# A change to a kernel

A Trainium2 kernel in Tile. Each change is traced through the code before it is run; then its result is given, and at the end why.

## The inputs

From the reference program:

~~~python
D_MODEL = 1024
BATCH = 1
SEQ = 256
DEPTH = 1
PLE_DIM = 256
D_FF = 2816
N_HEADS = 8
N_KV_HEADS = 2
HEAD_DIM = 64
HEADS_PER_GROUP = N_HEADS // N_KV_HEADS
NSA_WIDTH = N_HEADS * HEAD_DIM
KV_WIDTH = N_KV_HEADS * HEAD_DIM
S5_WIDTH = D_MODEL - NSA_WIDTH
S5_GROUP = 16
S5_GROUPS = S5_WIDTH // S5_GROUP
S5_STATE = 64
CMP_LEN = 32
CMP_STRIDE = 16
CMP_HIDDEN = 256
SEL_BLOCK = 64
SEL_TOPK = 16
WINDOW = 512
Q_BLOCK = 128
ROPE_THETA = 10000.0
RMS_EPS = 1e-6
NEG = -1e30
BIG = 1e9
IN_COLS = NSA_WIDTH + 6 * KV_WIDTH + 3 * N_HEADS + S5_WIDTH
DEPTH_2 = 2
CTX_LEN = 256
GRID_W = 64
N_BRANCH = 3
BRANCH_W = D_MODEL // 2
RET_HEADS = 4
RET_DK = BRANCH_W // RET_HEADS
DIFF_HEADS = 4
DIFF_DV = BRANCH_W // DIFF_HEADS
DIFF_DQK = DIFF_DV // 2
MLP_GROUPS = 4
MLP_GW = BRANCH_W // MLP_GROUPS
CHUNK = 128
RET_CHUNK = 128
ROPE_BASE = 10000.0
EPS = 1e-6
KV_SIZES = (BRANCH_W, BRANCH_W, BRANCH_W, BRANCH_W)
REST_SIZES = (BRANCH_W,) * 7 + (N_BRANCH * D_MODEL,)
def setup_inputs(seed=0):
    out = dict(first_inputs(seed))
    for name, value in second_inputs(seed + 1).items():
        if name != "x":
            out[name + "_2"] = value
    return out
def setup_inputs(seed=0):
    import zlib
    import numpy as np
    out = dict(_drawn_inputs(seed))
    spreads = {}
    factors = {'norm_mix': 3.14,
     'cmp_pe_k': 8.0,
     'cmp_pe_v': 2.784,
     's5_a_re': 8.0,
     's5_a_im': 2.718,
     's5_log_dt': 2.754,
     's5_b_re': 3.87,
     's5_b_im': 3.838,
     's5_c_re': 3.842,
     's5_c_im': 3.794,
     's5_b_glu': 8.0,
     'norm_ffn2': 2.827,
     'norm_ple': 6.127,
     'g_post_2': 2.675,
     'diff_lambda_q_2': 4.123,
     'diff_lambda_k_2': 8.0}
    for name, (base, spread) in spreads.items():
        noise = np.random.default_rng([zlib.crc32(name.encode()), seed]).standard_normal(out[name].shape)
        drawn = base * np.exp(spread * noise) if base else spread * noise
        out[name] = jnp.asarray(drawn.astype(out[name].dtype))
    for name, factor in factors.items():
        out[name] = (out[name] * factor).astype(out[name].dtype)
    return out
~~~

## The kernel

This version passes the check below. Parts that the changes do not touch are left out, as marked.

~~~python
import contextlib
import math
import numpy as np
import concourse.bacc as bacc
import concourse.bass as bass
import concourse.tile as tile
from concourse import mybir
from concourse.bass_utils import run_bass_kernel_spmd
F32 = mybir.dt.float32
F32R = mybir.dt.float32r
AF = mybir.ActivationFunctionType
ALU = mybir.AluOpType
AX = mybir.AxisListType
T = 256
D = 1024
# ... lines 16 to 34 left out
def _cst_layout():
# ... lines 36 to 41 left out
    )):
# ... lines 43 to 46 left out
        sizes.append(o)
# ... lines 48 to 107 left out
def _layout(i):
# ... lines 109 to 132 left out
    a["cb"] = np.broadcast_to(np.stack([i["c_2"][0], i["c_ctx_2"]])[None], (128, 2, D))
# ... lines 134 to 142 left out
    kc, vc, ks, vs, kw, vw = (w[:, 512 + 128 * n:640 + 128 * n] for n in range(6))
    g = w[:, 1280:1304].reshape(D, 8, 3).transpose(0, 2, 1).reshape(D, 24)
    u = w[:, 1304:1816]
    a["w_inB"] = _wb(np.concatenate([u, q, kc, ks, kw, vc], 1))
# ... lines 147 to 172 left out
    rk, rv, dk, dv, rq, rg, dq, dg, mu, mv, mg = s
    ml = w[:, :, 5632:8704]
    for l in range(2):
        a[f"wB{l}"] = _wb(np.concatenate([x[l] for x in (rk, rq, dk, dq, mu, mg)], 1))
        for nm, x in (("rk", rk), ("rv", rv), ("dv", dv), ("mv", mv), ("rg", rg), ("dg", dg)):
# ... lines 178 to 202 left out
BOFF = {"rk": 0, "rq": 4, "dk": 8, "dq": 12, "mu": 16, "mg": 20}
class Kern:
    def __init__(self, tc, nc, a, out):
        self.tc, self.nc, self.a, self.out = tc, nc, a, out
    def run(self):
        tc, nc = self.tc, self.nc
        with (
            tc.tile_pool(name="cst", bufs=1) as cst,
            tc.tile_pool(name="wr", bufs=3) as self.wr,
            tc.tile_pool(name="wh", bufs=3) as self.wh,
            tc.tile_pool(name="wl", bufs=3) as self.wl,
            tc.tile_pool(name="res", bufs=1) as self.res,
            tc.tile_pool(name="pair", bufs=1) as self.pairs,
            tc.tile_pool(name="nrm", bufs=2) as self.nrm,
            tc.tile_pool(name="cper", bufs=1) as self.cper,
            tc.tile_pool(name="dram", bufs=1, space=bass.MemoryType.DRAM) as dram,
            tc.tile_pool(name="mm", bufs=2, space=PSUM) as self.mm,
            tc.tile_pool(name="sm", bufs=2, space=PSUM) as self.sm,
            tc.tile_pool(name="ps2", bufs=2, space=PSUM) as self.ps2,
        ):
# ... lines 223 to 250 left out
            self.nrx = nrx.enter_context(tc.tile_pool(name="nrx", bufs=2, side="right"))
            with tc.tile_pool(name="s5c", bufs=1) as s5c:
                with tc.tile_pool(name="fe1", bufs=2, side="right") as fe:
# ... lines 254 to 256 left out
                ca = contextlib.ExitStack()
                self.ca = ca.enter_context(tc.tile_pool(name="ca", bufs=1, side="right"))
# ... lines 259 to 261 left out
            ca.close()
            self.every, self.half = EV_F2, H_F2
            with tc.tile_pool(name="kvp", bufs=1) as self.kvp:
                with tc.tile_pool(name="plep", bufs=1, side="right") as plep:
# ... lines 266 to 290 left out
    def split(self, src, shape, pools=None):
        nc = self.nc
        wr, wh, wl = pools or (self.wr, self.wh, self.wl)
# ... lines 294 to 298 left out
        if self.wrx and (self.nsplit % 4 == 1 if self.wx1 else self.nsplit % 5 in WX):
            wr = wh = wl = self.wrx
            xb = 1 if self.wx1 else None
        raw = wr.tile([128, 1024], F32, tag="raw", name="raw", bufs=xb)
        hi = wh.tile([128, 1024], F32R, tag="hi", name="hi", bufs=xb)
        lo = wl.tile([128, 1024], F32R, tag="lo", name="lo", bufs=xb)
        nc.sync.dma_start(raw[:, :n].rearrange(pat, **kw), src)
        nc.scalar.copy(hi[:, :n], raw[:, :n])
# ... lines 307 to 309 left out
        if cut:
            nc.gpsimd.tensor_tensor(lo[:, n - cut:n], raw[:, n - cut:n], hi[:, n - cut:n].bitcast(F32), op=ALU.subtract)
        eng.tensor_tensor(lo[:, :n - cut], raw[:, :n - cut], hi[:, :n - cut].bitcast(F32), op=ALU.subtract)
# ... lines 313 to 316 left out
        nc.tensor.matmul(ps, lh, rh, start=start, stop=False)
        nc.tensor.matmul(ps, lh, rl, start=False, stop=False)
        nc.tensor.matmul(ps, ll, rh, start=False, stop=stop)
    def tile_b(self, ps, w, pair, k0=0, first=True, last=True):
        wh, wl = w
# ... lines 322 to 326 left out
    def proj_b(self, w_ap, m0, pair, evac, alt=False):
        nk = w_ap.shape[2]
        for i in range(2):
            if alt:
                ps = self.sd("mmb").rearrange("p (a b) -> p a b", a=2)
            else:
                ps = self.mm.tile([128, 2, T], F32, tag="mm", name="mmb")
            for e in range(2):
                w = self.split(w_ap[m0 + 2 * i + e], (nk, 128))
                self.tile_b(ps[:, e, :], w, pair)
            evac(i, ps)
    def proj_a(self, w_ap, n, pair, kstep):
        ps = [self.mm.tile([128, 2, T], F32, tag="mm", name="mma").rearrange("p a b -> p (a b)") for _ in range(2)]
        xh, xl = pair
        for k0 in range(0, 8, kstep):
            kk = min(kstep, 8 - k0)
            wh, wl = self.split(w_ap[:, k0:k0 + kk, :], (kk, n))
            for t in range(2):
                for k in range(kk):
                    s = slice(t * 128, t * 128 + 128)
# ... lines 347 to 351 left out
    def new_pair(self, n, tag, pool=None):
        pool, bufs = (pool, 1) if pool and tag != "yg" else (pool or self.pairs, 1)
        return (pool.tile([128, n, T], F32R, tag=tag + "h", name=tag + "h", bufs=bufs),
                pool.tile([128, n, T], F32R, tag=tag + "l", name=tag + "l", bufs=bufs))
    def pair_from(self, pair, k, src):
        nc = self.nc
        nc.scalar.copy(pair[0][:, k, :], src)
        nc.vector.tensor_tensor(pair[1][:, k, :], src, pair[0][:, k, :].bitcast(F32), op=ALU.subtract)
    def gained(self, h, g, tag):
        nc = self.nc
        pair = self.new_pair(8, tag)
# ... lines 363 to 367 left out
    def sumsq(self, tiles, call=False, scale=None, acc=None, pre=False, first=False):
# ... lines 369 to 386 left out
        V = self.nc.vector
# ... lines 388 to 393 left out
        ps = self.sm.tile([128, 512], F32, tag="sm", name="bs")[:, :T]
        self.nc.tensor.matmul(ps, self.c("ones"), acc, start=True, stop=True)
        return ps
    def rstd(self, acc, site, eps=1e-6):
        nc = self.nc
        r = self.nrm.tile([128, T], F32, tag="rstd", name="rstd")
        if site in RT:
# ... lines 401 to 405 left out
            (nc.scalar.copy if RC else nc.vector.tensor_copy)(r, ps)
# ... lines 407 to 424 left out
    def scaled(self, h, g, r, tag, p):
        nc = self.nc
        pair = self.new_pair(8, tag)
# ... lines 428 to 434 left out
    def ffn(self, h, n, gain, l, fe, s5c=None, plep=None, rstd=None):
        nc = self.nc
        V = nc.vector
# ... lines 438 to 443 left out
        with self.tc.tile_pool(name="ffn" + n, bufs=2) as p, self.tc.tile_pool(name="fps" + n, bufs=2, space=PSUM) as fps:
            self.bg = [self.wmod(l, p, (1, 0) if l else (1,))]
            gp = {}
            def up(m):
# ... lines 448 to 463 left out
                nc.scalar.copy(gh, t)
# ... lines 465 to 487 left out
            def mid():
# ... lines 489 to 496 left out
                self.cpair1 = self.modulated(self.stream(self.ctx1), self.mods[1], 1, "A")
                for n in range(2):
                    nc.sync.dma_start(self.spill[n], self.cpair1[n].bitcast(F32))
# ... lines 500 to 506 left out
    def rope(self, p, ps, n, dst, cos, sin, half):
# ... lines 508 to 510 left out
        for a in range(128 // half):
            b = a ^ 1
            nc.scalar.copy(rot[b * half:(b + 1) * half], ps[a * half:(a + 1) * half, :n, :])
# ... lines 514 to 516 left out
    def mixer(self, h):
        with self.tc.tile_pool(name="mix", bufs=1) as p:
            return self.mixer_in(h, p)
    def mixer_in(self, h, p):
# ... lines 521 to 528 left out
        pair = self.gained(h, "mix", "A")
# ... lines 530 to 539 left out
        rp = tc.tile_pool(name="rope", bufs=2)
# ... lines 541 to 547 left out
        wB = self.a["w_inB"]
        def ev_u(i, ps):
            nc.vector.tensor_tensor(uT[:, 2 * i:2 * i + 2, :], ps, rb2, op=ALU.mult)
        self.proj_b(wB, 0, pair, ev_u, 0 in MA)
        def ev_q(i, ps):
            self.rope(rp_, ps, 2, qT[:, 2 * i:2 * i + 2, :], cosr, sinr, 32)
        self.proj_b(wB, 4, pair, ev_q, 1 in MA)
        def ev_k(i, ps):
            if i == 0:
                self.rope(rp_, ps, 2, kk[:, 0:2, :], cosr, sinr, 32)
            else:
                self.rope(rp_, ps, 1, kk[:, 2:3, :], cosr, sinr, 32)
                nc.vector.tensor_tensor(kk[:, 3, :], ps[:, 1, :], rstd, op=ALU.mult)
        self.proj_b(wB, 8, pair, ev_k, 2 in MA)
# ... lines 562 to 567 left out
        opair = self.new_pair(8, "A")
        with (
            tc.tile_pool(name="s5", bufs=2) as sp,
            tc.tile_pool(name="nsa", bufs=2) as np_,
            tc.tile_pool(name="s5p", bufs=1, space=PSUM) as self.s5p,
# ... lines 573 to 576 left out
        with tc.tile_pool(name="glu", bufs=2) as gp:
# ... lines 578 to 593 left out
    def s5_setup(self, sp, tp):
        nc, tc = self.nc, self.tc
        C = lambda nm: sp.tile([128, 16], F32, name="s5" + nm, tag="s5" + nm, bufs=1)
        V = nc.vector
# ... lines 598 to 603 left out
        are, aim = self.v("are"), self.v("aim")
# ... lines 605 to 650 left out
        for hf in range(2):
            hs = slice(8 * hf, 8 * hf + 8)
            bb = lambda z: z[:, hs, None].to_broadcast([128, 8, 32])
            tmp = tp.tile([128, T], F32, tag="t", name="ctmp").rearrange("p (a b) -> p a b", a=8)
            G.tensor_tensor(cr[:, hs, :], craws[0][:, hs, :], bb(br), op=ALU.mult)
            G.tensor_tensor(tmp, craws[1][:, hs, :], bb(bi), op=ALU.mult)
            G.tensor_tensor(cr[:, hs, :], cr[:, hs, :], tmp, op=ALU.subtract)
            tmp = tp.tile([128, T], F32, tag="t", name="ctmp").rearrange("p (a b) -> p a b", a=8)
            G.tensor_tensor(ci[:, hs, :], craws[0][:, hs, :], bb(bi), op=ALU.mult)
            G.tensor_tensor(tmp, craws[1][:, hs, :], bb(br), op=ALU.mult)
            G.tensor_tensor(ci[:, hs, :], ci[:, hs, :], tmp, op=ALU.add)
        nc.vector.tensor_scalar(ci, ci, -1.0, None, op0=ALU.mult)
        self.s5t = f, r, braw, cr, ci
    def s5(self, sp, uT):
        nc = self.nc
        V, G = nc.vector, nc.gpsimd
        tt = lambda o, x, y, op: V.tensor_tensor(o, x, y, op=op)
        f, r, braw, cr, ci = self.s5t
        for j in range(4):
            psy = self.s5p.tile([128, 512], F32, name="psy")[:, :T]
            for qq in range(4):
# ... lines 672 to 688 left out
                pb = self.s5p.tile([128, 512], F32, name="pbu").rearrange("p (a b) -> p a b", a=2)
                for ri in range(2):
                    nc.tensor.matmul(pb[:, ri, :], braw[q0:q0 + 32, j, ri, :], uT[q0:q0 + 32, j, :],
                                     start=True, stop=True, tile_position=(q0, 0))
                tt(t1, pb[:, 0, :], co, ALU.mult)
                tt(t2, pb[:, 1, :], si, ALU.mult)
                tt(t3, pb[:, 1, :], co, ALU.mult)
                tt(t4, pb[:, 0, :], si, ALU.mult)
# ... lines 697 to 700 left out
                V.tensor_tensor_scan(zr, rb, t1, 0.0, ALU.mult, ALU.add)
                V.tensor_tensor_scan(zi, rb, t3, 0.0, ALU.mult, ALU.add)
                u1, u2, u3, u4 = W("u1"), W("u2"), W("u3"), W("u4")
                tt(u1, zr, co, ALU.mult)
                tt(u2, zi, si, ALU.mult)
                tt(u3, zr, si, ALU.mult)
                tt(u4, zi, co, ALU.mult)
                G.tensor_tensor(u1, u1, u2, op=ALU.subtract)
                G.tensor_tensor(u3, u3, u4, op=ALU.add)
                nc.tensor.matmul(psy[q0:q0 + 32, :], cr[:, pr, :], u1, start=True, stop=False, tile_position=(0, q0))
                nc.tensor.matmul(psy[q0:q0 + 32, :], ci[:, pr, :], u3, start=False, stop=True, tile_position=(0, q0))
            y = W("y")
            V.scalar_tensor_tensor(y, uT[:, j, :], self.v("s5d", j), psy, op0=ALU.mult, op1=ALU.add)
            w = self.gelu2(lambda nm: W(nm), y, T)
            nc.vector.tensor_scalar(uT[:, j, :], w, 0.5, None, op0=ALU.mult)
    def glu(self, sp, yg, opair):
        nc = self.nc
        V = nc.vector
        ypair = self.new_pair(4, "yg", sp)
        for j in range(4):
            self.pair_from(ypair, j, yg[:, j, :])
        hb = sp.tile([128, 4], F32, name="hb")
        V.tensor_scalar(hb, self.v("bglu"), 0.5, None, op0=ALU.mult)
        def ev(i, ps):
            for e2 in range(2):
                m = 2 * i + e2
                t = sp.tile([128, T], F32, tag="gt", name="gt")
                nc.scalar.activation(t, ps[:, e2, :], AF.Tanh, scale=0.5, bias=hb[:, m:m + 1])
                V.scalar_tensor_tensor(t, t, 1.0, yg[:, m, :], op0=ALU.add, op1=ALU.mult)
                nc.scalar.mul(opair[0][:, 4 + m, :], t, 0.5)
                V.scalar_tensor_tensor(opair[1][:, 4 + m, :], t, 0.5, opair[0][:, 4 + m, :].bitcast(F32),
                                       op0=ALU.mult, op1=ALU.subtract)
# ... lines 733 to 739 stand in the diff
        for g in range(2):
            for rp in range(2):
                for a in range(2):
                    s = slice(64 * g, 64 * g + 64)
                    nc.vector.tensor_tensor(
                        blk[64 * rp:64 * rp + 64, 8 * a:8 * a + 8, g, :].rearrange("p b c -> p c b"),
                        v[s, a:a + 15, :, rp],
                        pe[s, rp, 8 * a:8 * a + 8][:, None, :].to_broadcast([64, 15, 8]), op=ALU.add)
# ... lines 748 to 754 stand in the diff
                nc.tensor.matmul(ps, blk[:, rr, :, :].rearrange("p a b -> p (a b)"), raw[:, r, :],
                                 start=rr == 0, stop=rr == 15)
        w = self.gelu2(lambda nm: p.tile([30, T], F32, tag=nm, name=nm, bufs=1), ps, T)
        pt = self.sm.tile([128, 512], F32, tag="sm", name="cpt")
        for m in range(2):
            nc.tensor.transpose(pt[:, 32 * m:32 * m + 30], w[:, 128 * m:128 * m + 128], self.c("ident")[:30, :30])
            hid_cb(m, pt[:, 32 * m:32 * m + 30])
    def nsa(self, p, qT, kk, vtok, gate, opair):
        nc = self.nc
        V = nc.vector
        ident = self.c("ident")
        wk2 = p.tile([128, 2, 128], F32, name="wk2", bufs=1)
        nc.sync.dma_start(wk2, self.a["wck2"])
        wv2 = p.tile([128, 2, 64], F32, name="wv2", bufs=1)
        nc.sync.dma_start(wv2, self.a["wcv2"])
        hidk = p.tile([128, 2, 30], F32, name="hidk", bufs=1)
        self.compress(p, "k", kk[:, 0, :], lambda m, w: nc.scalar.mul(hidk[:, m, :], w, 0.5))
        psk = self.sm.tile([128, 512], F32, tag="sm", name="psk")[:, :30]
        for m in range(2):
            nc.tensor.matmul(psk, wk2[:, m, :], hidk[:, m, :], start=m == 0, stop=m == 1)
        kcm = p.tile([128, 15], F32, name="kcm", bufs=1)
        nc.scalar.copy(kcm[0:64], psk[0:64, 0:15])
        nc.scalar.copy(kcm[64:128], psk[64:128, 15:30])
        hidv = p.tile([128, 2, T], F32, tag="hidv", name="hidv", bufs=1).rearrange("p m (g a c) -> p m g a c", g=2, a=4)
        nc.gpsimd.memset(hidv, 0.0)
        def cb(m, w):
            for g in range(2):
                nc.scalar.mul(hidv[:, m, g, :, 0:15],
                              w[:, 15 * g:15 * g + 15][:, None, :].to_broadcast([128, 4, 15]), 0.5)
        self.compress(p, "v", kk[:, 3, :], cb)
        psv = self.sm.tile([128, 512], F32, tag="sm", name="psv")[:, :128]
        for g in range(2):
# ... lines 787 to 790 left out
        nc.scalar.copy(vcm, psv)
        psc = []
        for e in range(2):
            pe_ = self.sm.tile([128, 512], F32, tag="sm", name="psc")[:, :128].rearrange("p (t h c) -> p t h c", t=2, h=4)
            psc.append(pe_)
            s = slice(64 * e, 64 * e + 64)
# ... lines 797 to 804 left out
        ca = self.c("cadd").rearrange("p (t c) -> p t c", t=2)[:, :, None, :].to_broadcast([128, 2, 8, 15])
        cm = self.c("cmul").rearrange("p (t c) -> p t c", t=2)[:, :, None, :].to_broadcast([128, 2, 8, 15])
        sb = st[:, :, :, None].to_broadcast([128, 2, 8, 15])
        with (self.tc.high_priority(HPS) if HPS else contextlib.nullcontext()):
            for e in range(2):
                V.tensor_tensor(sc[:, :, 4 * e:4 * e + 4, :], psc[e][:, :, :, 0:15], ca[:, :, 0:4, :], op=ALU.add)
# ... lines 811 to 820 left out
        for t in range(2):
            for hh in range(2):
                nc.tensor.transpose(pst[:, hh * 256 + t * 128:hh * 256 + t * 128 + 128],
                                    pc[:, t, 4 * hh:4 * hh + 4, :].rearrange("p h c -> p (h c)"), ident)
        pcT = p.tile([128, 2, T], F32, name="pcT", bufs=1)
        nc.scalar.copy(pcT, pst.rearrange("p (a b) -> p a b", a=2))
        mask = self.c("mask")
        for i in range(4):
            po = self.sm.tile([128, 512], F32, tag="sm", name="psO").rearrange("p (a b) -> p a b", a=2)
            a = 32 * i
            for t in range(2):
# ... lines 832 to 835 left out
                for e in range(2):
                    s = slice(64 * e, 64 * e + 64)
# ... lines 838 to 855 left out
                for kt in range(t + 1):
# ... lines 857 to 860 left out
                    nc.scalar.copy(pT[:, kt, :, :, :], pt)
                ts_ = slice(128 * t, 128 * t + 128)
# ... lines 863 to 868 left out
            for e in range(2):
                s = slice(64 * e, 64 * e + 64)
                nc.scalar.copy(opair[0][s, i, :], po[s, e, :])
# ... lines 872 to 880 left out
    def ple(self, p, h, pp):
        with self.tc.tile_pool(name="plps", bufs=2, space=PSUM) as pps:
# ... lines 883 to 885 left out
        pair = self.gained(h, "ple", "B")
# ... lines 887 to 902 left out
        V = self.nc.vector
# ... lines 904 to 906 left out
        V.tensor_tensor(self.gfe, g, g, op=ALU.mult)
        self.rsq(self.gfe, self.gfe, 1.0, p=0.5)
        V.tensor_tensor(self.gfm, g, self.mods[0][:, 8:16, 0], op=ALU.mult)
    def final_norm(self, h, mod):
# ... lines 911 to 913 left out
        pair = self.new_pair(8, "B")
# ... lines 915 to 925 left out
    def wmod(self, l, pool, js):
        nc = self.nc
        mod = self.mods[l]
        cb = pool.tile([128, len(js), D], F32, tag="cb", name="cb", bufs=1)
        self.after(cb[:, 0, 0:1])
        j0 = min(js)
        nc.sync.dma_start(cb, self.a["cb"][:, j0:j0 + len(js), :])
        nc.scalar.activation(cb, cb, AF.Silu)
# ... lines 934 to 936 left out
        for m in range(24):
# ... lines 938 to 942 left out
            for j in jj:
                o = w if j == jj[-1] else pool.tile([128, D], F32, tag="mp", name="mp", bufs=1)
                nc.vector.tensor_tensor_reduce(o, w, cb[:, j - j0, :], 1.0, 0.0, ALU.mult, ALU.add, mod[:, m, j:j + 1])
            yield
        js_ = slice(j0, j0 + len(js))
        n = len(js)
        b = self.v("bmod")[:, 24 * l:24 * l + 24]
        V = nc.vector
# ... lines 951 to 955 left out
    def modulated(self, x, mod, which, tag):
        nc = self.nc
        r = self.rstd(self.sumsq([x] * 8, call=True, pre=PQ & 4), 6)
        pair = self.new_pair(8, tag)
        for k in range(8):
            t = self.nrx.tile([128, T], F32, tag="mt", name="mt")
            nc.vector.tensor_tensor(t, x(k), r, op=ALU.mult)
            nc.vector.tensor_scalar(t, t, mod[:, 8 + k, which:which + 1], mod[:, k, which:which + 1],
# ... lines 964 to 973 left out
            t = self.nrx.tile([128, T], F32, tag="cx", name="cx")
# ... lines 975 to 979 left out
    def decays(self):
        nc = self.nc
        V = nc.vector
        C = lambda nm, n=16: self.cper.tile([128, n], F32, name="dec" + nm)
# ... lines 984 to 987 left out
        V.tensor_tensor(e, e, x, op=ALU.min)
        nc.scalar.activation(e, e, AF.Exp)
        V.tensor_scalar(s, e, 2.0, None, op0=ALU.add)
        V.reciprocal(s, s)
        V.tensor_tensor(s, s, e, op=ALU.mult)
        V.tensor_tensor(q, s, s, op=ALU.mult)
# ... lines 994 to 997 left out
        V.tensor_tensor(p, p, s, op=ALU.mult)
        lg = C("lg")
        V.tensor_scalar(lg, x, 0.0, None, op0=ALU.min)
        V.tensor_tensor(lg, lg, p, op=ALU.subtract)
        self.lg = lg
        lg257 = q
        V.tensor_scalar(lg257, lg, 257.0, None, op0=ALU.mult)
# ... lines 1005 to 1008 left out
        self.kdec = self.cper.tile([128, 2, 2, 4, 2], F32, name="kdec")
        for l in range(2):
            for d, nm in ((0, "jf"), (1, "jb")):
                for hh in range(4):
                    c = 8 * l + 4 * d + hh
                    nc.scalar.activation(self.kdec[:, l, d, hh, :], self.c(nm), AF.Exp, scale=lg[:, c:c + 1])
# ... lines 1015 to 1019 left out
        sm = self.cper.tile([128, 4], F32, name="lams")
        V.tensor_reduce(sm, pr, AX.X, ALU.add)
        nc.scalar.activation(sm, sm, AF.Exp)
        self.nlam = self.cper.tile([128, 2], F32, name="nlam")
# ... lines 1024 to 1027 left out
            V.tensor_scalar(self.nlam[:, l:l + 1], self.nlam[:, l:l + 1], -li, None, op0=ALU.add)
    def ctx_proj(self):
        self.p = self.ca
        pair = self.cpair0
        d = self.diff_proj(0, pair, True)
        r = self.ret_proj(0, pair, True)
        return pair, d, r
    def ctx_rest(self, st):
        pair, d, r = st
        with self.tc.tile_pool(name="cb", bufs=1) as self.p, self.tc.tile_pool(name="cbq", bufs=2) as self.q, self.tc.tile_pool(
            name="cbp", bufs=2, space=PSUM
        ) as self.pp:
            self.load_cst(1, self.p)
            self.every, self.half = EV_CB, H_CB
            self.decays()
            self.cdk, self.cdv = d[0], d[1]
            self.bg = [self.wmod(0, self.q, (0,))]
            self.layer(0, pair, None, 1, None, r, d, self.ca, self.ca)
            self.drain()
    def x_layers(self, x):
        nc = self.nc
        with self.tc.tile_pool(name="b2", bufs=1) as self.p, self.tc.tile_pool(name="b2q", bufs=2) as self.q, self.tc.tile_pool(
            name="b2p", bufs=2, space=PSUM
        ) as self.pp:
            self.load_cst(1, self.p)
            self.load_cst(2, self.p)
            if WB:
                self.wrx, self.wx1 = self.q, True
            self.every, self.half = EV_B2, H_B2
            self.qb = self.p.tile([128, 2, 4, T], F32R, name="qb")
            self.zero_half(self.qb)
            cpair = self.cpair1
            pair = self.final_norm(x, self.mods[0])
# ... lines 1061 to 1071 stand in the diff
        if r is None:
            r = self.ret_proj(l, pair, False)
        sg = self.gate_tok(l, "rg", pair)
        oret = self.ret_attn(l, *r, st, sg)
        if which:
            self.st = self.ret_states(0, r[0], r[1])
        if d is None:
            d = self.diff_proj(l, pair, False)
        sg = self.gate_tok(l, "dg", pair)
        odif = self.diff_attn(l, *d, None if which else self.cdk, None if which else self.cdv, sg, bool(which))
        mp = self.mlp_proj(l, pair)
        p0, self.p = self.p, ypool or self.p
        ys = [self.feat_tile(f"y{n}") for n in range(2)]
        self.p = p0
        bg = self.mlp_apply(*mp)
        self.merge_branch(l, pair, 0, oret, ys, bg=bg, which=which)
        for _ in bg:
            pass
        omlp = self.new_pair(4, "op", self.p)
        for g in range(4):
            self.pair_from(omlp, g, mp[3][:, g, :])
        self.merge_branch(l, pair, 1, omlp, ys, which=which)
        yp = []
        self.merge_branch(l, pair, 2, odif, ys, yp, ypool=ypool, which=which)
        if not l and not which:
            self.cpair1 = self.new_pair(8, "A")
            for n in range(2):
                self.nc.gpsimd.dma_start(self.cpair1[n], self.spill[n])
        if l:
            xt, grow = self.token_major(x)
        if l:
            return self.merge_tok(yp, xt, grow)
        return self.merge(l, yp, x, which, opool or self.p)
    def states(self, l, krow, rv):
        nc = self.nc
        st = (self.kvp if l else self.cper).tile([128, 2, 4, 128], F32, name="st")
        for d in range(2):
            ps = self.sm.tile([128, 512], F32, tag="sm", name="pss").rearrange("p (h c) -> p h c", h=4)
            for hh in range(4):
                for t in range(2):
                    kd = (self.kvp if l else self.p).tile([128, 128], F32, tag="kd", name="kd", bufs=2)
                    nc.scalar.activation(kd, krow(t, hh), AF.Copy, scale=self.kdec[:, l, d, hh, t:t + 1])
                    nc.tensor.matmul(ps[:, hh, :], kd, rv[:, t, hh * 128:hh * 128 + 128], start=t == 0, stop=t == 1)
            nc.vector.tensor_copy(st[:, d, :, :], ps)
        return st
    def tok_proj(self, l, nm, pair, tag="V"):
        nc = self.nc
        ps = self.proj_a(self.a[f"wA{l}{nm}"], 512, pair, 2)
        dst = self.tok_tile(tag + nm, tag)
        for t in range(2):
            nc.scalar.copy(dst[:, t, :], ps[t])
        return dst
    def feat_tile(self, name, tag="F", dt=F32):
        if tag != "F":
            return self.cper.tile([128, 4, T], dt, tag=tag, name=name)
        return self.p.tile([128, 4, T], dt, tag="F", name=name, bufs=self.nbuf("F"))
    def tok_tile(self, name, tag="V"):
        if tag != "V":
            return self.cper.tile([128, 2, 512], F32, tag=tag, name=name)
# ... lines 1131 to 1137 stand in the diff
        return self.q.tile([128, 2, T], F32, tag="at", name=name, bufs=4)
    def t1(self, name):
        return self.q.tile([128, T], F32, tag="t1", name=name, bufs=3)
    def th(self, name):
        return self.q.tile([128, T], F32, tag="th", name=name, bufs=2)
    def tq(self, name):
        return self.q.tile([128, T], F32, tag="tq", name=name, bufs=2)
    def td(self, name, n):
        return self.q.tile([128, n], F32, tag=name, name=name, bufs=1)
    def sd(self, name):
        return self.ps2.tile([128, 512], F32, tag="sd", name=name)
    def feat_proj(self, l, nm, pair, rope=None, tag="F"):
        nc = self.nc
        dst = self.feat_tile("f" + nm, tag)
        def ev(i, ps):
            d = dst[:, 2 * i:2 * i + 2, :]
            if rope is None:
                nc.scalar.copy(d, ps)
            else:
                cos, sin, half = rope
                self.rope(self.t2, ps, 2, d, self.c(cos), self.c(sin), half)
        self.proj_b(self.a[f"wB{l}"], BOFF[nm], pair, ev)
        return dst
    def stacked_proj(self, l, nm, pair, rope, pool, tag, stack):
        dst = pool.tile([128, 2, 4, T], F32R, tag=tag, name="s" + nm, bufs=1)
        def ev(i, ps):
            if rope:
                t = self.t2("rd")
                cos, sin, half = rope
                self.rope(self.t2, ps, 2, t, self.c(cos), self.c(sin), half)
                ps = t
            stack(ps, (dst,), slice(2 * i, 2 * i + 2))
        self.proj_b(self.a[f"wB{l}"], BOFF[nm], pair, ev)
        return dst
    def stack_k(self, src, d, hs):
        nc = self.nc
        for m in range(2):
            a, b = slice(64 * m, 64 * m + 64), slice(64 - 64 * m, 128 - 64 * m)
            nc.scalar.copy(d[0][a, m, hs, :], src[a])
            nc.vector.tensor_tensor(d[0][b, m, hs, :], src[a], d[0][a, m, hs, :].bitcast(F32), op=ALU.subtract)
    def stack_q(self, src, qa, qb, hs):
        nc = self.nc
        for m in range(2):
            a, b = slice(64 * m, 64 * m + 64), slice(64 - 64 * m, 128 - 64 * m)
            nc.scalar.copy(qa[a, m, hs, :], src[a])
            (nc.gpsimd if QP & (1 << m) else nc.vector).tensor_copy(qa[b, m, hs, :], qa[a, m, hs, :])
            nc.vector.tensor_tensor(qb[a, m, hs, :], src[a], qa[a, m, hs, :].bitcast(F32), op=ALU.subtract)
    def zero_half(self, q):
        for m in range(2):
            self.nc.gpsimd.memset(q[64 - 64 * m:128 - 64 * m, m].bitcast(F32), 0.0)
    def gate_proj(self, l, nm, pair):
        nc = self.nc
        dst = self.p.tile([128, 4, T], F32, tag="sg", name="sg" + nm, bufs=2)
        def ev(i, ps):
            d = dst[:, 2 * i:2 * i + 2, :]
            t = self.t2("gt")
            nc.scalar.activation(t, ps, AF.Tanh, scale=0.5)
            nc.vector.scalar_tensor_tensor(d, t, 1.0, ps, op0=ALU.add, op1=ALU.mult)
        self.proj_b(self.a[f"wB{l}"], BOFF[nm], pair, ev)
# ... lines 1197 to 1200 left out
        for t, ps in enumerate(self.proj_a(self.a[f"wA{l}{nm}"], 512, pair, 2)):
# ... lines 1202 to 1207 left out
    def kv_state(self, l, rk, rv):
        return self.states(l, lambda t, hh: rk[:, t, hh * 128:hh * 128 + 128], rv)
    def head_out(self, po, sg, opair, i, fac):
# ... lines 1211 to 1218 left out
        for t in range(2):
            o = self.th("hot").rearrange("p (a b) -> p a b", a=2)
            for e in range(2):
                hh = 2 * i + e
                nc.vector.scalar_tensor_tensor(o[:, e, :], po[:, t, e, :], ss[:, t, e:e + 1],
                                               sg[:, t, hh * 128:hh * 128 + 128], op0=ALU.mult, op1=ALU.mult)
                nc.tensor.transpose(pt[:, e, t * 128:t * 128 + 128], o[:, e, :], self.c("ident"))
        hi, lo = (z[:, 2 * i:2 * i + 2, :] for z in opair)
        nc.scalar.mul(hi, pt, 0.5 * fac)
        nc.vector.scalar_tensor_tensor(lo, pt, 0.5 * fac, hi.bitcast(F32), op0=ALU.mult, op1=ALU.subtract)
    def ret_proj(self, l, pair, is_ctx):
        rope = None if is_ctx else ("cosr", "sinr", 64)
        rk = self.feat_proj(l, "rk", pair, rope)
        rv = self.tok_proj(l, "rv", pair)
        rq = self.feat_proj(l, "rq", pair, rope)
        return rk, rv, rq
    def ret_attn(self, l, rk, rv, rq, st, sg):
        nc = self.nc
        opair = self.new_pair(4, "op", self.p)
        G = nc.gpsimd
        for i in range(2):
            po = self.pp.tile([128, 512], F32, tag="po", name="rpo").rearrange("p (t e b) -> p t e b", t=2, e=2)
            for e in range(2):
                hh = 2 * i + e
                cf, cb = 8 * l + hh, 8 * l + 4 + hh
# ... lines 1244 to 1249 left out
                lf, lb = self.lg[:, cf:cf + 1], self.lg[:, cb:cb + 1]
# ... lines 1251 to 1257 left out
                for jt in range(2):
                    nc.tensor.matmul(ps[:, jt, :], rk[:, hh, jt * 128:jt * 128 + 128], rq[:, hh, :],
                                     start=True, stop=True)
                    nc.vector.scalar_tensor_tensor(P[:, jt, :], ps[:, jt, :], 128.0 ** -0.5,
                                                   dec[:, 128 - 128 * jt:384 - 128 * jt], op0=ALU.mult, op1=ALU.mult)
                qd = []
                for d in range(0 if st is None else 2):
                    z = self.tq("qd")
                    if d == 0:
                        nc.scalar.activation(z, self.c("t1"), AF.Exp, scale=self.lg[:, cf:cf + 1])
                    else:
                        nc.scalar.activation(z, self.c("t1"), AF.Exp, scale=self.nlg[:, cb:cb + 1],
                                             bias=self.lg257[:, cb:cb + 1])
                    G.tensor_tensor(z, z, rq[:, hh, :], op=ALU.mult)
                    qd.append(z)
                for t in range(2):
                    s = slice(t * 128, t * 128 + 128)
                    for jt in range(2):
                        nc.tensor.matmul(po[:, t, e, :], P[:, jt, s], rv[:, jt, hh * 128:hh * 128 + 128],
                                         start=jt == 0, stop=jt == 1 and st is None)
                    for d, z in enumerate(qd):
                        nc.tensor.matmul(po[:, t, e, :], z[:, s], st[:, d, hh, :], start=False, stop=d == 1)
            self.head_out(po, sg, opair, i, 1.0)
        return opair
    def ret_states(self, l, rk, rv):
        nc = self.nc
        tr = []
        for t in range(2):
            pt = self.sm.tile([128, 512], F32, tag="sm", name="rkt")
            for hh in range(4):
                nc.tensor.transpose(pt[:, hh * 128:hh * 128 + 128], rk[:, hh, t * 128:t * 128 + 128], self.c("ident"))
            s = self.q.tile([128, 2, T], F32, tag="rP", name="rkr", bufs=2).rearrange("p a b -> p (a b)")
            nc.scalar.copy(s, pt)
# ... lines 1291 to 1301 stand in the diff
        dq = self.stacked_proj(l, "dq", pair, rope, self.pairs, "Ah", lambda s, d, hs: self.stack_q(s, *d, qb, hs)), qb
        return dk, dv, dq
    def diff_attn(self, l, dk, dv, dq, cdk, cdv, sg, is_ctx):
# ... lines 1305 to 1317 stand in the diff
        li = 0.8 - 0.6 * math.exp(-0.3 * l)
        for i in range(2):
            po = self.pp.tile([128, 512], F32, tag="po", name="dpo").rearrange("p (t e b) -> p t e b", t=2, e=2)
            for e in range(2):
                hh = 2 * i + e
                for t in range(2):
                    aT = self.q.tile([128, 4, 128], F32, tag="aT", name="aT")
                    pm = []
                    l_ = self.q.tile([128, 2], F32, tag="dl", name="dl")
                    mx = self.q.tile([128, 2], F32, tag="dm", name="dm")
                    for m in range(2):
                        ps = self.sd("dps")
# ... lines 1330 to 1335 stand in the diff
                        V.tensor_scalar(mx[:, m:m + 1], mx[:, m:m + 1], -0.125, None, op0=ALU.mult)
                        pp = self.at(f"dp{m}").rearrange("p a b -> p (a b)")[:, :nk]
                        nc.scalar.activation(pp, ps[:, :nk], AF.Exp, bias=mx[:, m:m + 1], scale=0.125,
                                             accum_out=l_[:, m:m + 1])
                        pm.append(pp)
                    V.reciprocal(l_, l_)
                    V.tensor_tensor(l_[:, 1:2], l_[:, 1:2], self.nlam[:, l:l + 1], op=ALU.mult)
                    V.tensor_scalar(pm[0], pm[0], l_[:, 0:1], None, op0=ALU.mult)
                    V.scalar_tensor_tensor(pm[0], pm[1], l_[:, 1:2], pm[0], op0=ALU.mult, op1=ALU.add)
                    pt = self.sd("dpt").rearrange("p (k q) -> p k q", q=128)
                    for kt in range(nkt):
                        nc.tensor.transpose(pt[:, kt, :], pm[0][:, kt * 128:kt * 128 + 128], self.c("ident"))
                    nc.scalar.copy(aT[:, :nkt, :], pt[:, :nkt, :])
                    for kt in range(nkt):
                        nc.tensor.matmul(po[:, t, e, :], aT[:, kt, :],
                                         vs[kt // 2][:, kt % 2, hh * 128:hh * 128 + 128],
                                         start=kt == 0, stop=kt == nkt - 1)
            self.head_out(po, sg, opair, i, 1.0 - li)
        return opair
    def mlp_proj(self, l, pair):
        nc = self.nc
        V = nc.vector
        ps = self.proj_a(self.a[f"wA{l}mv"], 512, pair, 2)
        vn = self.tok_tile("vn")
        for t in range(2):
            nc.scalar.copy(vn[:, t, :], ps[t])
        for t in range(2):
            b = self.q.tile([128, 6], F32, tag="bn", name="bn")
            mv = self.q.tile([128, 2], F32, tag="bmv", name="bmv")
            V.bn_stats(b, vn[:, t, :])
            V.bn_aggr(mv, b)
            self.rsq(mv[:, 1:2], mv[:, 1:2], 1.0)
            V.tensor_scalar(vn[:, t, :], vn[:, t, :], mv[:, 0:1], mv[:, 1:2], op0=ALU.subtract, op1=ALU.mult)
# ... lines 1369 to 1372 left out
        mu = self.feat_proj(l, "mu", pair)
        return vn, ws, bs, mu, self.gate_proj(l, "mg", pair)
    def mlp_apply(self, vn, ws, bs, mu, sg):
        nc = self.nc
        V = nc.vector
        for g in range(4):
            ps = self.pp.tile([128, 512], F32, tag="po", name="mps")[:, :T].rearrange("p (a b) -> p a b", a=2)
            for c in range(2):
                nc.tensor.matmul(ps[:, c, :], vn[:, c, g * 128:g * 128 + 128], ws[:, g, :], start=True, stop=True)
            t = self.t1("mlt").rearrange("p (a b) -> p a b", a=2)
            V.tensor_tensor(t, ps, bs[:, g, :][:, None, :].to_broadcast([128, 2, 128]), op=ALU.add)
            tf = t.rearrange("p a b -> p (a b)")
            V.scalar_tensor_tensor(mu[:, g, :], tf, 0.5, mu[:, g, :], op0=ALU.mult, op1=ALU.mult)
            V.tensor_tensor(mu[:, g, :], mu[:, g, :], sg[:, g, :], op=ALU.mult)
            yield
    def merge_branch(self, l, pair, b, ob, ys, out=None, bg=iter(()), ypool=None, which=0):
        nc = self.nc
        V = nc.vector
        for m in range(8):
            ps = self.mmp(m % 2 and b in AB, "mmm")
            self.tile_b(ps[:, 0, :], self.split(self.a[f"wml{l}"][8 * b + m], (8, 128)), pair)
            self.tile_b(ps[:, 1, :], self.split(self.a[f"wbo{l}"][b, m], (4, 128)), ob)
            if m % MG == MG1:
                next(bg, None)
            if which:
                self.tick()
            y = ys[m // 4][:, m % 4, :]
            t = self.t1("yt")
            nc.scalar.activation(t, ps[:, 0, :], AF.Tanh, scale=0.5)
            if b == 0:
                V.scalar_tensor_tensor(y, t, 1.0, ps[:, 1, :], op0=ALU.add, op1=ALU.mult)
                continue
            V.scalar_tensor_tensor(t, t, 1.0, ps[:, 1, :], op0=ALU.add, op1=ALU.mult)
            if out is None:
                nc.gpsimd.tensor_tensor(y, y, t, op=ALU.add)
                continue
# ... lines 1409 to 1418 stand in the diff
                                   op1=ALU.subtract)
    def token_row(self, s):
        nc = self.nc
        dg = self.t2("dg")[:, 0, :].rearrange("p (a b) -> p a b", a=2)
        nc.vector.tensor_tensor(dg, self.c("ident")[:, None, :].to_broadcast([128, 2, 128]),
                                s[:, :, None].to_broadcast([128, 2, 128]), op=ALU.mult)
        ps = self.sm.tile([128, 512], F32, tag="sm", name="row")[:, :T]
        nc.tensor.matmul(ps, self.c("ones"), dg.rearrange("p a b -> p (a b)"), start=True, stop=True)
        return ps
    def step(self, x, out, sums):
        nc = self.nc
        V = nc.vector
        ps = self.sm.tile([128, 512], F32, tag="sm", name="cols")[:, :16].rearrange("p (n t c) -> p n t c", n=4, t=2)
        for n, a in enumerate(sums):
            for t in range(2):
                nc.tensor.matmul(ps[:, n, t, :], a[:, t * 128:t * 128 + 128], self.c("ones")[:, 0:2],
                                 start=True, stop=True)
        so, sg, sxg, sx = (ps[:, n, :, 0] for n in range(4))
        z = self.q.tile([128, 3, 2], F32, tag="stp", name="stp", bufs=1)
        r, r1, t = (z[:, n, :] for n in range(3))
        self.rsq(r, so, 1.0 / D)
        pr = self.token_row(r)
        V.tensor_tensor(t, sg, r, op=ALU.mult)
        V.scalar_tensor_tensor(t, sxg, 2.0, t, op0=ALU.mult, op1=ALU.add)
        V.tensor_tensor(t, t, r, op=ALU.mult)
        V.tensor_tensor(t, t, sx, op=ALU.add)
        V.tensor_scalar(t, t, 0.0, None, op0=ALU.max)
        self.rsq(r1, t, 1.0 / D)
        pr1 = self.token_row(r1)
        pair = self.new_pair(8, "B")
        mod = self.mods[1]
        self.gate_x = True
        for m in range(8):
# ... lines 1452 to 1464 left out
    def token_major(self, x):
        nc = self.nc
        xt = self.pairs.tile([128, 8, T], F32, tag="Ah", name="xt", bufs=1).rearrange("p a b -> p (a b)").rearrange("p (t n) -> p t n", t=2)
        grow = self.feat_tile("grow").rearrange("p a b -> p (a b)")
        nc.gpsimd.dma_start(grow, self.grow.rearrange("a p -> (a p)")[None, :].to_broadcast([128, D]))
        for t in range(2):
            for m0 in (0, 4):
# ... lines 1472 to 1475 left out
                nc.scalar.copy(xt[:, t, m0 * 128:m0 * 128 + 512], ps)
        return xt, grow
    def merge_tok(self, yp, xt, grow):
        nc = self.nc
        V = nc.vector
        o = self.pairs.tile([128, 8, T], F32, tag="Al", name="ot", bufs=1).rearrange("p a b -> p (a b)").rearrange("p (t n) -> p t n", t=2)
        ss = self.q.tile([128, 2, 3], F32, tag="stp", name="ss", bufs=1)
        for n, (c0, cn) in enumerate(((0, 512), (512, 256), (768, 256))):
            ps = [self.mmp(n == 1, "mmw").rearrange("p a b -> p (a b)")[:, :cn] for t in range(2)]
            kk = 1024 // cn
            for k0 in range(0, 8, kk):
                wh, wl = self.split(self.a["wo1"][:, k0:k0 + kk, c0:c0 + cn], (kk, cn))
                for t in range(2):
                    s = slice(t * 128, t * 128 + 128)
# ... lines 1490 to 1493 left out
            for t in range(2):
# ... lines 1495 to 1497 left out
                if n < 2:
                    continue
# ... lines 1500 to 1502 left out
                if t == 0:
# ... lines 1504 to 1507 left out
                    continue
                with self.tc.issue_after(pre.ins):
                    for e, c, rr in ((0, 512, r0), (1, 0, r), (1, 512, r)):
                        s = slice(c, c + 512)
                        V.scalar_tensor_tensor(xt[:, e, s], o[:, e, s], rr, xt[:, e, s], op0=ALU.mult, op1=ALU.add)
                        nc.sync.dma_start(self.out[:, e, s], xt[:, e, s])
    def merge(self, l, yp, x, which, opool):
        nc = self.nc
        V = nc.vector
        mod = self.mods[l]
        outs = []
        for n in range(2):
            p0, self.p = self.p, self.p if n else opool
            outs.append(self.feat_tile(f"o{n}"))
            self.p = p0
        out = lambda m: outs[m // 4][:, m % 4, :]
        j = 1 if which else 0
# ... lines 1525 to 1535 left out
        step = l == 0 and not which
        if step:
            sx, sg, sxg = self.th("sx"), self.td("dec", 384)[:, :T], self.tq("sxg")
# ... lines 1539 to 1554 left out
        for m in range(8):
# ... lines 1556 to 1558 left out
            if which:
# ... lines 1560 to 1562 left out
                continue
# ... lines 1564 to 1577 left out
~~~

## The check

Each version is built for the chip and then run in the instruction-level simulator with its race detector on. The run must end, and the outputs must be finite and agree with the reference within bounds. A version can fail by a data race, a semaphore race, a deadlock, NaN or inf, wrong values, a read of memory that it has not written, or a refusal by the build. The simulator fills memory that was never written with NaN and refuses most reads of bytes that still belong to an earlier tile. Tile gives a tile its slot at its first write; tiles of one tag take their slots in the order in which the code first writes them, while other ready work may be reordered; a deadlock over slots is found when the kernel is built. The race detector takes semaphore waits and drains, with what follows from them, as order. Queue order serves between TensorE's matmuls and transposes, except in the row-tile case below; on another engine it does not order a compute instruction's write after an earlier compute instruction's read, whatever the distance. It also counts as data races, when nothing orders them, two engines on one PSUM bank and 32-partition quadrant, reads included; two matmuls from different row tiles of one tiling mode into one bank and quadrant; and two Pool instructions in which different Q7 cores both read or both write the same 16 partitions, the cores being counted from each operand's start partition. A wait on an engine's compute instruction covers its earlier compute instructions. Most reads of SBUF or PSUM bytes last written under another tensor's name are refused, padding included.

## Change 1, to the kernel above

~~~diff
--- before.py
+++ after.py
@@ -733,7 +733,7 @@
         self.proj_b(self.a["wglu"], 0, ypair, ev)
     def compress(self, p, n, src, hid_cb):
         nc = self.nc
-        pe = p.tile([128, 2, 16], F32, tag="pe", name="pe")
+        pe = p.tile([128, 2, 16], F32, tag="pe", name="pe", bufs=1)
         nc.sync.dma_start(pe, self.a["pe" + n].rearrange("p (a b) -> p a b", a=2))
         blk = p.tile([128, 2, 2, T], F32, tag="s_", name="blk").rearrange("p a b c -> p (a b c)")[:, :480].rearrange("p (a b c) -> p a b c", a=16, b=2)
         v = src.rearrange("p (c b r) -> p c b r", b=8, r=2)
@@ -748,7 +748,7 @@
         ps = self.sm.tile([128, 512], F32, tag="sm", name="cps")[:30, :T]
         w1 = self.a[f"wc{n}1"]
         for r4 in range(4):
-            raw = self.wr.tile([128, 1024], F32, tag="raw", name="cw").rearrange("p (a b) -> p a b", a=4)
+            raw = p.tile([128, 4, T], F32, tag="cw", name="cw", bufs=2)
             nc.sync.dma_start(raw, w1[:, 4 * r4:4 * r4 + 4, :])
             for r in range(4):
                 rr = 4 * r4 + r
@@ -1061,11 +1061,14 @@
             kv = self.tok_proj(1, "rv", cpair)
             rk = self.kv_rk(1, cpair)
             r = self.ret_proj(0, pair, False)
+            raw, self.cdk = self.cdk, self.p.tile([128, 2, 4, T], F32R, tag="kc", name="kc")
+            for i in range(2):
+                self.stack_k(raw[:, 2 * i:2 * i + 2, :], (self.cdk,), slice(2 * i, 2 * i + 2))
             st = [self.st, self.kv_state(1, rk, kv)]
             for l in range(2):
                 if l:
                     self.cdv = self.tok_proj(1, "dv", self.cpair1, tag="cdv")
-                    self.cdk = self.stacked_proj(1, "dk", self.cpair1, None, self.cper, "cdk", self.stack_k)
+                    self.cdk = self.stacked_proj(1, "dk", self.cpair1, None, self.p, "kc", self.stack_k)
                 pair = self.layer(l, pair, x, 0, st[l], r=None if l else r)
     def layer(self, l, pair, x, which, st, r=None, d=None, opool=None, ypool=None):
         ys = None
@@ -1131,7 +1134,7 @@
         p = self.kvp if self.p.name == "b2" else self.p
         return p.tile([128, 2, 512], F32, tag="V", name=name, bufs=2 if p is self.kvp else 1)
     def nbuf(self, tag):
-        return {"ca": {"F": 3, "V": 1}, "cb": {"F": 1, "V": 1}, "b2": {"F": 4, "V": 2}}[self.p.name][tag]
+        return {"ca": {"F": 2, "V": 1}, "cb": {"F": 1, "V": 1}, "b2": {"F": 4, "V": 2}}[self.p.name][tag]
     def t2(self, name):
         return self.q.tile([128, 2, T], F32, tag="t2", name=name, bufs=3)
     def at(self, name):
@@ -1291,11 +1294,19 @@
             tr.append(s)
         return self.states(l, lambda t, hh: tr[t][:, hh * 128:hh * 128 + 128], rv)
     def diff_proj(self, l, pair, is_ctx):
+        nc = self.nc
         rope = None if is_ctx else ("cosd", "sind", 32)
         if is_ctx:
-            dk = self.stacked_proj(l, "dk", pair, None, self.cper, "cdk", self.stack_k)
+            dk = self.feat_proj(l, "dk", pair, rope, tag="cdk")
             dv = self.tok_proj(l, "dv", pair, tag="cdv")
-            return dk, dv, self.feat_proj(l, "dq", pair, rope)
+            dq = self.p.tile([128, 2, 4, T], F32, tag="dqz", name="dqz")
+            self.zero_half(dq)
+            def ev(i, ps):
+                for m in range(2):
+                    a = slice(64 * m, 64 * m + 64)
+                    nc.scalar.copy(dq[a, m, 2 * i:2 * i + 2, :], ps[a])
+            self.proj_b(self.a[f"wB{l}"], BOFF["dq"], pair, ev)
+            return dk, dv, dq
         dk = self.stacked_proj(l, "dk", pair, rope, self.pairs, "Al", self.stack_k)
         dv = self.tok_proj(l, "dv", pair)
         qb = self.qb
@@ -1305,13 +1316,6 @@
         nc = self.nc
         V = nc.vector
         ks, vs = ([dk], [dv]) if is_ctx else ([cdk, dk], [cdv, dv])
-        if is_ctx:
-            raw, dq = dq, self.new_pair(8, "A")
-            dq = [x.rearrange("p (m h) t -> p m h t", m=2) for x in dq]
-            self.zero_half(dq[1])
-            for n in range(2):
-                hs = slice(2 * n, 2 * n + 2)
-                self.stack_q(raw[:, hs, :], *dq, hs)
         opair = self.new_pair(4, "od", self.p)
         nk = 256 * len(ks)
         nkt = nk // 128
@@ -1330,6 +1334,9 @@
                         tq = slice(t * 128, t * 128 + 128)
                         for b, kt_ in enumerate(ks):
                             pb = ps[:, 256 * b:256 * b + 256]
+                            if is_ctx:
+                                nc.tensor.matmul(pb, dq[:, m, hh, tq], kt_[:, hh, :], start=True, stop=True)
+                                continue
                             nc.tensor.matmul(pb, dq[0][:, m, hh, tq], kt_[:, m, hh, :], start=True, stop=False)
                             nc.tensor.matmul(pb, dq[1][:, m, hh, tq], kt_[:, m, hh, :], start=False, stop=True)
                         V.tensor_reduce(mx[:, m:m + 1], ps[:, :nk], AX.X, ALU.max)
@@ -1409,10 +1416,10 @@
             V.tensor_tensor(y, y, t, op=ALU.add)
             if m == 0:
                 his = self.new_pair(4, "op", self.p)
+                if which:
+                    ylo = ypool.tile([128, 2, 4, T], F32R, tag="dqz", name="ylo")
             if m % 4 == 0:
-                p0, self.p = self.p, ypool or self.p
-                out.append((his[m // 4], self.feat_tile(f"ylo{m // 4}", dt=F32R)))
-                self.p = p0
+                out.append((his[m // 4], ylo[:, m // 4] if which else self.feat_tile(f"ylo{m // 4}", dt=F32R)))
             hi, lo = out[m // 4]
             nc.scalar.mul(hi[:, m % 4, :], y, 0.5)
             V.scalar_tensor_tensor(lo[:, m % 4, :], y, 0.5, hi[:, m % 4, :].bitcast(F32), op0=ALU.mult,
~~~

### Trace

1. Hunks in order.
- `compress`: `pe` goes to `bufs=1` in the `nsa` pool (tag `pe`).
- `compress`: the `cw` staging tile moves from `self.wr` tag `raw` to the `nsa` pool, tag `cw`, [128,4,T] F32, `bufs=2`.
- `x_layers`: new tile `kc` [128,2,4,T] F32R in `b2`, filled by `stack_k` from the old `self.cdk`; layer 1's `cdk` goes to `b2` tag `kc` instead of `cper` tag `cdk`.
- `nbuf`: tag `F` in `ca` from 3 to 2 slots.
- `diff_proj` (ctx): `dk` is a plain F32 [128,4,T] tile in `cper` tag `cdk`; `dq` is F32 [128,2,4,T] in `ca` tag `dqz`, half zeroed, half copied from PSUM.
- `diff_attn`: the ctx block with `new_pair(8, "A")`, `zero_half`, `stack_q` is removed.
- `diff_attn`: ctx scores are one F32 matmul into the `sd` PSUM tile.
- `merge_branch`: for `which`, the low halves go to `ylo` in `ypool` tag `dqz`; otherwise `feat_tile` in `self.p`.

2. `pe` with one slot. `compress` runs for "k", then "v". The second `dma_start(pe, ...)` needs the slot after the eight `tensor_tensor` reads of the first `pe`. Those reads depend only on `kk[:, 0, :]` and the first `blk`, not on anything in the "v" call, so no cycle forms.

3. `cw` tiles. r4 = 0,1,2,3 take slots 0,1,0,1; the DMA of r4 = 2 waits for the matmuls rr = 0..3, and r4 = 3 for rr = 4..7. "v" continues the same rotation. The shape [128,4,256] equals the old rearranged view, so `raw[:, r, :]` is fully written by the DMA. Space: 2 × 4096 = 8192 B more in `nsa`, 128 B less for `pe`. The other tiles live in that phase are left out, so the total cannot be formed.

4. `dqz` contents. `zero_half`: m = 0 clears partitions 64..127 of `dq[:, 0]`, m = 1 clears 0..63 of `dq[:, 1]`. `ev`: m = 0 writes partitions 0..63 of `dq[:, 0, 2i:2i+2]`, m = 1 writes 64..127 of `dq[:, 1, 2i:2i+2]`, for i = 0, 1. All 128 × 2 × 4 × 256 elements are written under the name `dqz`. Both PSUM readers are ScalarE, which may read PSUM; GpSimd touches only SBUF. Do the two Pool memsets race? Counted from each start partition, cores 0..3 write partitions 64..127 in the first and 0..63 in the second; no 16-partition group is written by both. `.bitcast(F32)` on an F32 tile keeps the dtype; the Trainium skill does not say how the builder treats it.

5. Ctx scores. `matmul(pb, dq[:, m, hh, tq], kt_[:, hh, :])`: lhsT [128,128], rhs [128,256], both F32, K = 128. For m = 0 the zero rows 64..127 cancel the m = 1 key features, giving q₀·k₀; for m = 1 symmetric. `dk` is fully written by `nc.scalar.copy(d, ps)` for i = 0, 1, so no NaN meets a zero. `ks = [dk]`, nk = 256, one matmul with `start=True, stop=True` per fresh `sd` tile, and the reduce and exp read only `ps[:, :nk]`. The plain product is the quantity the hi/lo sum approximated.

6. Removed block. It wrote a new pair of tag `A` in `self.pairs`. Tile derives waits from accesses, so only the edges of those tiles vanish. Its absence removes one claim on the single `Ah`/`Al` slots; later claims (`cpair1` in `mid`) wait on whichever tile last held them, which is earlier than before.

7. Tag `F` in `ca` with 2 slots. Order of first writes: `diff_proj` now takes none (`tag="cdk"` goes to `cper`); `ret_proj` takes `frk` slot 0, `frq` slot 1. Then `layer` sets `self.p = ypool` (`ca`) for `y0`, `y1`. `frq` is last read in `ret_attn`, `frk` in `ret_states`; neither depends on `merge_branch`. `y0` is first written at b = 0, m = 0 and `y1` at m = 4; the two take the slots of `frk` and `frq`. `mu` is allocated with `self.p = cb`. In `merge`, `o0` goes to `opool = ca`, a fifth `F` tile needing a slot of `y0` or `y1`; both are last read by `nc.scalar.mul(hi..., y, 0.5)` and the following `scalar_tensor_tensor` in branch 2, which do not need `o0`. Old count: `fdq, frk, frq` plus `ylo0` beside `y0, y1` needed 3; both extras are gone. Two slots suffice.

8. `ylo` on tag `dqz`. Pool `ca` has `bufs=1`; both tiles are 2×4×256×4 = 8192 B. `ylo` is first written at m = 0 of branch 2, after `ps[:, 1, :]`, which needs `odif`, which needs every score matmul on `dq`; the slot is free by then. `ylo[:, m // 4]` is [128,4,T]; `lo[:, m % 4, :]` for m = 0..7 covers all of it, written as F32R by VectorE. `which` is passed in the branch-2 call, and `ylo` is bound at m = 0 before `m % 4 == 0` uses it. In `x_layers` `ypool` is None, so the dropped pool swap was a no-op there.

9. `kc` for layer 0. `raw` is the ctx `dk`, in the persistent `cper`, shape [128,4,T], matching `raw[:, 2i:2i+2, :]`. `stack_k`, m = 0: hi to partitions 0..63 of `[:, 0]`, lo to 64..127; m = 1 mirrored; i = 0, 1 cover all heads. New feature: `src` is now in SBUF, so the `tensor_tensor` has two SBUF inputs. The Trainium skill's "VectorE: DVE Perf Modes" warns of inputs starting in different quadrants; here `src[a]` and `d[0][a, m, hs, :]` share slice `a`, so both start at partition 0 or both at 64. `stacked_proj` with rope already feeds an SBUF `t` through the same lines.

10. `kc` for layer 1. Same tag, `bufs=1` (pool default for the first, explicit for the second). Its first write waits for layer 0's score matmuls. Meanwhile its `mm` PSUM tile holds one of two slots; the code issues it after all of layer 0, and tiles of tag `mm` are first written in code order, so no layer-0 `mm` tile queues behind it. No cycle.

11. Space. `cper` tag `cdk` falls from 8192 to 4096 B; `ca` loses 4096 (F) and gains 8192 (`dqz`): net 0 with `cper`. In the `x_layers` phase `b2` gains 8192 against −4096: net +4096 B. In the `nsa` phase +8064 − 4096 = +3968 B if `ca` is open then, −128 B relative otherwise is not the case, since `cw` is added regardless: net +3968 B with `ca` closed, +8064 B with it open. The pool sizes that decide this are left out.

12. Weighing. No certain fault appears in the printed lines. The riskiest new access is `ylo` reusing the `dqz` slot, closed by its dependence on `odif` through `tile_b(ps[:, 1, :], ..., ob)`; next is the two-slot `F` rotation of step 7. The open item is SBUF growth of 4 to 8 KiB in two phases, which would be a build refusal. The forecast is a pass, with that refusal the main alternative.

Verdict before the run: it passes the check (chance of passing: 62 in 100).

### Result

The version passed the check. It also gave the right result on a Trainium2 chip.

## Why change 1 passed

A near version deadlocked:

~~~text
DeadlockException: Deadlock detected!
Tile cx_8163 (needed by I-8164, InstDMACopy from kernel.py::977) is waiting for a slot of tag 'cx' (without tag= or offset=, a tile's tag is its name) of pool 'nrx' (bufs=2); all of that tag's slots are held by cx_8149, cx_8156.
Tile ylo0_7448 (needed by I-7450, InstTensorScalarPtr from kernel.py::1425) is waiting for a slot of tag 'F' of pool 'ca' (bufs=2); all of that tag's slots are held by y0_6459, y1_6460.
Tile hi_7968 (needed by I-7971, InstTensorCopy from kernel.py::306) is waiting for a slot of tag 'hi' (without tag= or offset=, a tile's tag is its name) of pool 'wh' (bufs=3); all of that tag's slots are held by hi_7862, hi_7881, hi_7933.
[cut]
~~~

From that version to this one:

~~~diff
--- before.py
+++ after.py
@@ -1300,5 +1300,5 @@
             dk = self.feat_proj(l, "dk", pair, rope, tag="cdk")
             dv = self.tok_proj(l, "dv", pair, tag="cdv")
-            dq = self.p.tile([128, 2, 4, T], F32, name="dqz")
+            dq = self.p.tile([128, 2, 4, T], F32, tag="dqz", name="dqz")
             self.zero_half(dq)
             def ev(i, ps):
@@ -1417,8 +1417,8 @@
             if m == 0:
                 his = self.new_pair(4, "op", self.p)
+                if which:
+                    ylo = ypool.tile([128, 2, 4, T], F32R, tag="dqz", name="ylo")
             if m % 4 == 0:
-                p0, self.p = self.p, ypool or self.p
-                out.append((his[m // 4], self.feat_tile(f"ylo{m // 4}", dt=F32R)))
-                self.p = p0
+                out.append((his[m // 4], ylo[:, m // 4] if which else self.feat_tile(f"ylo{m // 4}", dt=F32R)))
             hi, lo = out[m // 4]
             nc.scalar.mul(hi[:, m % 4, :], y, 0.5)
~~~

The weak point was `"ca": {"F": 2, ...}`. In the context layer `y0` and `y1` hold both `F` slots when branch 2 of `merge_branch` starts; `y0` is read until m = 3 and `y1` until m = 7. The rule comes from the check's description and the message: a tile needs a free slot of its tag at its first write, and tiles of one tag are first written in code order.

The near version still took `self.feat_tile(f"ylo{m // 4}", dt=F32R)` from `ca`. Its message shows `ylo0_7448` waiting on tag 'F', held by `y0_6459` and `y1_6460`. I-7450 comes from line 1425, the line after `nc.scalar.mul(hi[:, m % 4, :], y, 0.5)` (line 1424 by the hunk's count): `V.scalar_tensor_tensor(lo[:, m % 4, :], y, 0.5, ...)`, which first writes `ylo0` at m = 0. That instruction itself reads `y0`, so `y0` cannot be released first. `y1` is read until m = 7 by writes into `ylo1`, which queues behind `ylo0`. The `cx` and `hi` waits are likely downstream. Tile found the cycle while building, so no program existed.

The original kernel had the same lines, protected by `"F": 3`. The `b2` path keeps the `feat_tile` call with `"F": 4`.

The passing version uses `ylo = ypool.tile([128, 2, 4, T], F32R, tag="dqz", name="ylo")`. It shares the one 8192 B `dqz` slot with `dq`. The last readers of `dq` are the score matmuls in `diff_attn`, and the first write of `ylo` already depends on them through `odif`, so no cycle forms.

The trace in hindsight. Steps 7 and 8 decided it: two `F` slots suffice once `ylo` leaves the tag, and `dqz` is free through `odif`.

Step 11 first says "+3968 B if `ca` is open then". The value is +8064 B with `ca` open and +3968 B with it closed, as the step then corrects.

Step 2 says the reads "depend only on `kk[:, 0, :]` and the first `blk`". They also need the first `pe` load; its conclusion stands.

Step 6 guessed at the earlier holders of tag `A`. Steps 7 and 8 leaned on left-out parts of `merge` and `tile_b`.

The build settles the space doubt of steps 3 and 11 and the `.bitcast(F32)` doubt of step 4.

To carry over. When a change lowers a tag's `bufs`, list that tag's tiles in order of first write and count how many are live at each first write, including tiles read by the very instruction that writes the new one. A tile moved onto another tag can take the previous holder's slot without a cycle when that holder's last readers depend neither on the moved tile nor on anything that queues behind it.
